# A change to a kernel

A Trainium2 kernel in Tile. Each change is traced through the code before it is run; then its result is given, and at the end why.

## The inputs

From the reference program:

~~~python
D_MODEL = 1024
BATCH = 1
SEQ = 512
DEPTH = 2
WINDOWS = (128, 512, 2048)
DILATIONS = (1, 4, 16)
N_GROUPS = 3
HEADS_PER_GROUP = 8
HEAD_DIM = 128
N_ATTN_HEADS = N_GROUPS * HEADS_PER_GROUP
ATTN_OUT_WIDTH = HEADS_PER_GROUP * HEAD_DIM
QKV_WIDTH = N_GROUPS * 3 * HEADS_PER_GROUP * HEAD_DIM
NUM_BUCKETS = 32
MAX_DISTANCE = 2048
LRU_WIDTH = D_MODEL
LRU_BLOCKS = 4
LRU_BLOCK_WIDTH = LRU_WIDTH // LRU_BLOCKS
LRU_CONV_WIDTH = 4
LRU_C = 8.0
D_FF = 3 * D_MODEL
FFN_CONV_WIDTH = 3
RMS_EPS = 1e-6
NEG_INF = -1e30
N_ATTN_LAYERS = (DEPTH + 1) // 2
N_LRU_LAYERS = DEPTH // 2
kernel_name = "hybrid_dilated_attn_rglru_convffn"
_drawn_inputs = setup_inputs
def setup_inputs(seed: int = 0) -> dict:
    key = jax.random.key(seed)
    ks = jax.random.split(key, 32)
    f32 = jnp.float32
    nrm = lambda k, shape, s: jax.random.normal(k, shape, f32) * s
    gain = lambda k: 1.0 + 0.05 * jax.random.normal(k, (DEPTH, D_MODEL), f32)
    a_target = jax.random.uniform(ks[20], (N_LRU_LAYERS, LRU_WIDTH), f32, 0.9, 0.999)
    p = a_target ** (1.0 / LRU_C)
    lam = jnp.log(p) - jnp.log1p(-p)
    return {
        "x": nrm(ks[0], (BATCH, SEQ, D_MODEL), 1.0),
        "norm_mix_pre": gain(ks[1]),
        "norm_mix_post": gain(ks[2]),
        "norm_ffn_pre": gain(ks[3]),
        "norm_ffn_post": gain(ks[4]),
        "rel_bias": nrm(ks[5], (NUM_BUCKETS, N_ATTN_HEADS), 0.5),
        "attn_w_qkv": nrm(ks[6], (N_ATTN_LAYERS, D_MODEL, QKV_WIDTH), D_MODEL ** -0.5),
        "attn_w_o": nrm(ks[7], (N_ATTN_LAYERS, ATTN_OUT_WIDTH, D_MODEL), ATTN_OUT_WIDTH ** -0.5),
        "lru_w_in": nrm(ks[8], (N_LRU_LAYERS, D_MODEL, 2 * LRU_WIDTH), D_MODEL ** -0.5),
        "lru_conv_w": nrm(ks[9], (N_LRU_LAYERS, LRU_CONV_WIDTH, LRU_WIDTH), LRU_CONV_WIDTH ** -0.5),
        "lru_conv_b": nrm(ks[10], (N_LRU_LAYERS, LRU_WIDTH), 0.02),
        "lru_ga_w": nrm(ks[11], (N_LRU_LAYERS, LRU_BLOCKS, LRU_BLOCK_WIDTH, LRU_BLOCK_WIDTH), LRU_BLOCK_WIDTH ** -0.5),
        "lru_ga_b": nrm(ks[12], (N_LRU_LAYERS, LRU_BLOCKS, LRU_BLOCK_WIDTH), 0.02),
        "lru_gx_w": nrm(ks[13], (N_LRU_LAYERS, LRU_BLOCKS, LRU_BLOCK_WIDTH, LRU_BLOCK_WIDTH), LRU_BLOCK_WIDTH ** -0.5),
        "lru_gx_b": nrm(ks[14], (N_LRU_LAYERS, LRU_BLOCKS, LRU_BLOCK_WIDTH), 0.02),
        "lru_lambda": lam,
        "lru_w_out": nrm(ks[15], (N_LRU_LAYERS, LRU_WIDTH, D_MODEL), LRU_WIDTH ** -0.5),
        "ffn_w_up": nrm(ks[16], (DEPTH, D_MODEL, 2 * D_FF), D_MODEL ** -0.5),
        "ffn_conv_w": nrm(ks[17], (DEPTH, FFN_CONV_WIDTH, 2 * D_FF), FFN_CONV_WIDTH ** -0.5),
        "ffn_conv_b": nrm(ks[18], (DEPTH, 2 * D_FF), 0.02),
        "ffn_w_down": nrm(ks[19], (DEPTH, D_FF, D_MODEL), D_FF ** -0.5),
    }
def setup_inputs(seed=0):
    import zlib
    import numpy as np
    out = dict(_drawn_inputs(seed))
    spreads = {}
    factors = {'lru_ga_b': 28.589, 'lru_gx_b': 8.0}
    for name, (base, spread) in spreads.items():
        noise = np.random.default_rng([zlib.crc32(name.encode()), seed]).standard_normal(out[name].shape)
        drawn = base * np.exp(spread * noise) if base else spread * noise
        out[name] = __import__('jax').numpy.asarray(drawn.astype(out[name].dtype))
    for name, factor in factors.items():
        out[name] = (out[name] * factor).astype(out[name].dtype)
    return out
~~~

## The kernel

This version passes the check below. Parts that the changes do not touch are left out, as marked.

~~~python
import math
from contextlib import ExitStack
import numpy as np
import concourse.bass as bass
import concourse.tile as tile
from concourse import mybir
from concourse.masks import make_identity
from concourse._compat import with_exitstack
F32 = mybir.dt.float32
F32R = mybir.dt.float32r
I32 = mybir.dt.int32
AF = mybir.ActivationFunctionType
ALU = mybir.AluOpType
AX = mybir.AxisListType
P = 128
S = 512
D = 1024
KD = D // P
HEADS = 8
HD = 128
D_FF = 3 * D
EPS = 1e-6
NEG = -1e30
BUCKETS = 32
MAX_DISTANCE = 2048
SCALE = HD**-0.5
TOE = 384
W_UNITS = 8
RAW_BUFS = 2
SLOTS = {"gate": 1, "pair": 2}
CHAINS = {"first": 0, "sum": 0, "first1": 1, "add1": 1, "sum1": 1}
GEN_BUFS = 29
TOE_BUFS = 2
CP_PAD = 8
WARM = 14
PAIRS = [(0, None), (1, None), (3, 2), (5, 4), (7, 6), (9, 8), (10, None), (11, None)]
WIDE_STEPS = (1, 2, 2, 2)
TOKEN_PACE = (1, 1, 1, 1, 1, 1, 1, 1)
SHORT_ORDER = [
    ([0, 1], [0, 1, 2]), ([0], [3]), ([2, 3], [0]), ([1], [3]), ([2, 3], [1]), ([2], [2, 3]), ([3], [2, 3]),
]
LAST_ORDER = [
    ([0, 1], [0, 1, 2]), ([2], [0]), ([0], [3]), ([1], [3]), ([3], [0]), ([2, 3], [1]), ([2], [2, 3]), ([3], [2, 3]),
]
VALUE_STEPS = [("l", 1, 1), ("l", 2, 0), ("l", 2, 1), ("l", 3, 0), ("l", 3, 1), ("s", 0, 0)]
VALUE_STEPS += [("s", 0, 2), ("s", 0, 3), ("s", 1, 0), ("s", 1, 1), ("s", 1, 2), ("s", 1, 3)]
def _bucket(dist):
    max_exact = BUCKETS // 2
    d = np.maximum(dist, 1).astype(np.float64)
    large = max_exact + (
        np.log(d / max_exact) / np.log(MAX_DISTANCE / max_exact) * (BUCKETS - max_exact)
    ).astype(np.int32)
    large = np.minimum(large, BUCKETS - 1)
    return np.where(dist < max_exact, dist, large).astype(np.int32)
# ... lines 55 to 58 left out
    rows = [
        np.where((n0 >= 0) & (n0 <= 128), _bucket(np.clip(n0, 0, 128)), BUCKETS),
        np.where((n1 >= 0) & (n1 <= 127), _bucket(np.clip(n1, 0, 127) * 4), BUCKETS),
        np.where((n1 >= 0) & (n1 <= 127) & (n1 % 4 == 0), _bucket(np.clip(n1, 0, 127) // 4 * 16), BUCKETS),
    ]
# ... lines 64 to 103 left out
):
    nc = tc.nc
    ctx.enter_context(tc.manual_schedule())
    cp = ctx.enter_context(tc.tile_pool(name="cp", bufs=1))
    twice = cp.tile([P, CP_PAD], F32, tag="pad", name="pad")
    htp = ctx.enter_context(tc.tile_pool(name="htp", bufs=1))
    wp = ctx.enter_context(tc.tile_pool(name="wp", bufs=W_UNITS))
    gp = ctx.enter_context(tc.tile_pool(name="gp", bufs=GEN_BUFS))
    sp = ctx.enter_context(tc.tile_pool(name="sp", bufs=8))
    pp = ctx.enter_context(tc.tile_pool(name="pp", bufs=8, space=bass.MemoryType.PSUM))
    dp = ctx.enter_context(tc.tile_pool(name="dp", bufs=1, space=bass.MemoryType.DRAM))
    uid = [0]
    def nm(s):
        uid[0] += 1
        return f"{s}{uid[0]}"
    def gen(dt=F32, s="g"):
        return gp.tile([P, 512], dt, tag="g", name=nm(s))
    def psum(s="ps"):
        return pp.tile([P, 512], F32, tag="ps", name=nm(s))
    def small(cols, s="s"):
        return sp.tile([P, cols], F32, tag=f"s{cols}", name=nm(s))
    mm = nc.tensor.matmul
    ident = cp.tile([P, P], F32, tag="ident", name="ident")
    make_identity(nc, ident)
    xs_sb = []
    def load_x(t, cuts=1, src=None):
        xt = htp.tile([P, D], F32, tag="x", name=nm("x"), bufs=8)
        n = D // cuts
        for i in range(cuts):
            c = slice(i * n, (i + 1) * n)
            nc.sync.dma_start(xt[:, c], (x[0, t * P : (t + 1) * P, :] if src is None else src)[:, c])
        return xt
    def gains(*srcs, eng=nc.gpsimd):
        g = cp.tile([P, 2, D], F32, tag="gain", name=nm("gain"))
        for i, (src, layer) in enumerate(srcs):
            row = src[layer]
            eng.dma_start(g[:, i, :], bass.AP(tensor=row.tensor, offset=row.offset, ap=[[0, P], [1, D]]))
        return [g[:, i, :] for i in range(2)]
    def split(hi, lo, raw):
        nc.scalar.activation(hi, raw, AF.Copy)
        nc.vector.tensor_tensor(lo, raw, hi.bitcast(F32), op=ALU.subtract)
    plan = []
    state = {"dma": 0, "cv": 0, "live": 0, "next": 0, "read": 0, "rows": False, "hold": False, "slots": 4}
    raws, units, pieces = {}, {}, []
    sides, first_tiles = [], []
    total = {"busy": [False, False], "open": True, "sum": None}
    def parts_of(kind, raw):
        if kind == "feat":
            return [raw[:, :, m * P : (m + 1) * P] for m in range(2)]
        if kind in CHAINS and not kind.startswith("sum"):
            return []
        if kind == "duo":
            return [raw[:, 4 * i : 4 * i + 4, :] for i in range(2)]
        if kind == "value" or kind in CHAINS and raw.shape[2] == 512:
            return [raw[:, 2 * i : 2 * i + 2, :] for i in range(2)]
        if kind in SLOTS:
            return raw
        if kind == "rows":
            return [raw[:, i : i + 1, :] for i in range(2)]
        return [raw]
    def pump(limit=2, now=False):
        for _ in range(limit):
            while not pieces and state["cv"] < state["dma"]:
                i = state["cv"]
                pieces.extend((i, j, u) for j, u in enumerate(parts_of(plan[i][0], raws.pop(i))))
                state["cv"] += 1
            if pieces and state["live"] < W_UNITS:
                i, j, raw = pieces.pop(0)
                last = not pieces
                hi, lo = (
                    wp.tile([P] + list(raw.shape[1:]), F32R, tag=t, name=nm("w" + t)) for t in ("hi", "lo")
                )
                if i < 2 or now:
                    low_parts()
                    h = raw.shape[1] // 2
                    cuts = [(slice(None), slice(0, h)), (slice(None), slice(h, 2 * h))]
                    if raw.shape[1] == 1:
                        cuts = [(slice(None), slice(0, 1), slice(n, n + 512)) for n in (0, 512)]
                    for c in cuts:
                        split(hi[c], lo[c], raw[c])
                    if last:
                        done_reading(i)
                else:
                    nc.scalar.activation(hi, raw, AF.Copy)
                    low_parts()
                    late.append((i, j, lo, raw, hi, last))
                units[i, j] = (hi, lo)
                state["live"] += 1
            loads()
    late = []
    def low_parts():
        for i, _, lo, raw, hi, last in late:
            nc.vector.tensor_tensor(lo, raw, hi.bitcast(F32), op=ALU.subtract)
            if last:
                done_reading(i)
        late.clear()
    def done_reading(i):
        kind = plan[i][0]
        if kind in CHAINS:
            total["busy"][CHAINS[kind]] = False
        elif kind in SLOTS:
            state["slots"] += SLOTS[kind]
        else:
            state["read"] += 1
    def loads():
        while state["dma"] < len(plan):
            kind = plan[state["dma"]][0]
            if kind in CHAINS:
                full = total["busy"][CHAINS[kind]] or not total["open"]
            elif kind in SLOTS:
                full = state["slots"] < SLOTS[kind]
            else:
                full = state["dma"] - state["read"] >= RAW_BUFS
            if full:
                break
            load()
    def add_up(i, kind, cols, srcs):
        first, n = kind.startswith("first"), CHAINS[kind]
        if total["sum"] is None:
            total["sum"] = cp.tile([P, 512 // cols, 4, cols], F32, tag="gain", name=nm("sum"))
        part = total["sum"][:, n]
        at = 0
        for src, m in srcs:
            dst = part[:, :, at : at + m]
            if first:
                nc.sync.dma_start(dst, src)
            else:
                nc.gpsimd.dma_start(dst, src, accum_op=ALU.add)
            at += m
        raws[i] = part
        total["busy"][n] = kind.startswith("sum")
        state["read"] += 1
        state["dma"] += 1
    def load():
        i = state["dma"]
        kind, kd, cols, srcs = plan[i]
        if kind in CHAINS:
            return add_up(i, kind, cols, srcs)
        if kind in SLOTS:
            n = SLOTS[kind]
            raw = [htp.tile([P, kd // n, cols], F32, tag="x", name=nm("raw"), bufs=8) for _ in range(n)]
            state["read"] += 1
            state["slots"] -= n
        else:
            raw = wp.tile([P, kd, cols], F32, tag="raw", name=nm("raw"), bufs=RAW_BUFS)
        at = 0
        for src, n in srcs:
            if kind == "pair":
                for k in range(n):
                    nc.sync.dma_start(raw[k], src[:, k : k + 1, :])
            elif kind == "gate":
                nc.sync.dma_start(raw[0][:, at : at + n, :], src)
            elif i < 2:
                for k in (0, 2):
                    nc.sync.dma_start(raw[:, k : k + 2, :], src[:, k : k + 2, :])
            else:
                nc.sync.dma_start(raw[:, :, at : at + n] if kind in ("value", "duo", "one") else raw[:, at : at + n, :], src)
            at += n
        raws[i] = raw
        state["dma"] += 1
    def chunk():
        i = state["next"]
        state["next"] += 1
        return i
    def take(i, j):
        while (i, j) not in units:
            before = state["live"]
            pump(1, True)
            if before == state["live"]:
                low_parts()
                loads()
                pump(1, True)
            assert before != state["live"], (i, j, plan[i][0], state, total["busy"], total["open"])
        if any((i, j) == key[:2] for key in late):
            low_parts()
        return units[i, j]
    def done(n=1):
        state["live"] -= n
    def side(steps, delay=1, late=False):
        sides.append([delay, steps, late])
    def tick():
        run_sides(False)
        if not state["hold"]:
            pump(1 if state["live"] >= W_UNITS - 2 else 2)
        if state["rows"]:
            low_parts()
            loads()
        run_sides(True)
    def run_sides(late):
        for s in list(sides):
            if s[2] != late:
                continue
            s[0] -= 1
            if s[0] <= 0:
                try:
                    s[0] = next(s[1])
                except StopIteration:
                    sides.remove(s)
    def drain():
        while sides:
            tick()
    def w_cols(w, c0):
        plan.append(("feat", KD, 256, [(w[:, c0 : c0 + 256].rearrange("(k p) c -> p k c", p=P), KD)]))
    def w_value(w, *cuts):
        for i in range(2):
            rows = w[i * 512 : (i + 1) * 512, :]
            plan.append(
                ("value", 4, 512, [(rows[:, c0 : c0 + n].rearrange("(k p) c -> p k c", p=P), n) for c0, n in cuts])
            )
    def w_quarter(kind, w, i, cuts):
        rows = w[i * 512 : (i + 1) * 512, :]
        plan.append(
            (kind, 4, 512, [(rows[:, c0 : c0 + n].rearrange("(k p) c -> p k c", p=P), n) for c0, n in cuts])
        )
    def w_rows(w, r0, kind="rows"):
        plan.append((kind, 2, D, [(w[r0 : r0 + 256, :].rearrange("(k p) c -> p k c", p=P), 2)]))
    PASSES = [(0, 0), (0, 1), (1, 0)]
    def mm3(dst, l, r, start, stop):
        for n, (a, b) in enumerate(PASSES):
            mm(dst, l[a], r[b], start=start and n == 0, stop=stop and n == 2)
    def rms(parts, before=None, after=None):
        ss, b, v, y, q = small(2), small(1), small(1), small(1), small(1)
        for i, h in enumerate(parts):
# ... lines 327 to 340 left out
    def root_table():
        one = small(1)
        nc.scalar.activation(one, ident[:, 0:1], AF.Sqrt)
    def halves(ap):
        return [ap[:, 0:512], ap[:, 512:1024]]
    def new_hT():
        return tuple(htp.tile([P, KD, S], F32R, tag=f"hT{i}", name=nm(f"hT{i}")) for i in range(2))
    def prenorm(t, hT, g, wait):
        xh, gh = halves(xs_sb[t]), halves(g)
        xs = [gen(s="xs") for _ in range(2)]
        def gained(i):
            nc.vector.tensor_tensor(xs[i], xh[i], gh[i], op=ALU.mult)
        y, q = rms(xh, lambda: gained(0), lambda: gained(1))
        for i in range(2):
            nc.vector.tensor_scalar(xs[i], xs[i], y, q, op0=ALU.mult, op1=ALU.mult)
        yield wait
        transposed(t, xs, hT)
    def transposed(t, xs, hT, parts=(0, 1)):
        for i in parts:
            ps = psum("tr")
            for k in range(4):
                nc.tensor.transpose(ps[:, k * P : (k + 1) * P], xs[i][:, k * P : (k + 1) * P], ident)
            ps3 = ps.rearrange("p (k c) -> p k c", k=4)
            hi = hT[0][:, 4 * i : 4 * i + 4, t * P : (t + 1) * P]
            lo = hT[1][:, 4 * i : 4 * i + 4, t * P : (t + 1) * P]
            nc.scalar.activation(hi, ps3, AF.Copy)
            nc.vector.tensor_tensor(lo, ps3, hi.bitcast(F32), op=ALU.subtract)
# ... lines 368 to 399 left out
    def postnorm(t, banks, g, final):
        xh, gh = halves(xs_sb[t]), halves(g)
        u = [gen(s="post") for _ in range(2)]
        def gained(i):
            nc.vector.tensor_tensor(u[i], banks[i], gh[i], op=ALU.mult)
        y, q = rms(banks, lambda: gained(0), lambda: gained(1))
        nc.vector.tensor_tensor(y, y, q, op=ALU.mult)
        for i in range(2):
            nc.vector.scalar_tensor_tensor(xh[i], u[i], y, xh[i], op0=ALU.mult, op1=ALU.add)
            if final:
                nc.sync.dma_start(out[0, t * P : (t + 1) * P, i * 512 : (i + 1) * 512], xh[i])
    def norms(t, banks, post_g, pre_g, hT, spill):
        state["hold"] = t >= 2
        postnorm(t, banks, post_g, hT is None)
        if spill:
            nc.sync.dma_start(spill[t], xs_sb[t])
        if hT is not None:
            yield from prenorm(t, hT, pre_g, 3 if t == 3 else 4)
        if t == 3:
            state["hold"] = False
            total["open"] = True
    def feat(W, hT, dst, n0, n1):
        for k in range(KD):
            mm3(
                dst[:, n0:n1],
                [w[:, k, :] for w in W],
                [h[:, k, n0:n1] for h in hT],
                k == 0,
                k == KD - 1,
            )
    def corner(hT, i, j):
        return lambda a: hT[a][:, 4 * i : 4 * i + 4, j * 256 : (j + 1) * 256]
    def token_sums(hT):
        made = {}
        terms_of = {
            3: [((1, 1), 1), ((0, 1), -1)],
            2: [((0, 0), 1)],
            4: [((1, 0), -1)],
            1: [((0, 1), 1), ((0, 0), -1)],
        }
        def make(pace):
            pace = iter(pace)
            prior, rest = None, []
            for name in (3, 2, 4, 1):
                hi, lo = (htp.tile([P, 4, 256], F32R, tag="x", name=nm("T"), bufs=8) for _ in range(2))
                made[name] = hi, lo
                parts = [(corner(hT, *ij)(x).bitcast(F32), sg) for ij, sg in terms_of[name] for x in range(2)]
                if name in (3, 1):
                    first = parts.pop(0)[0]
                    prior = [first[:, 2 * h : 2 * h + 2] for h in range(2)]
                r = [gen(s="run").rearrange("p (k c) -> p k c", k=2) for _ in range(2)]
                for h in range(2):
                    k = slice(2 * h, 2 * h + 2)
                    a = prior[h]
                    for b, sg in parts:
                        nc.vector.tensor_tensor(r[h], a, b[:, k], op=ALU.add if sg > 0 else ALU.subtract)
                        a = r[h]
                    nc.scalar.activation(hi[:, k], r[h], AF.Copy)
                    for f in rest:
                        f()
                    rest = [
                        lambda k=k, a=a, hi=hi, lo=lo: nc.vector.tensor_tensor(
                            lo[:, k], a, hi[:, k].bitcast(F32), op=ALU.subtract
                        )
                    ]
                    yield next(pace)
                prior = r
            rest[0]()
        return (lambda name: lambda a: made[name][a]), make
    def feat_tiles(n, hT, sink, halves=False, between=None):
        if halves:
            ids = [chunk() for _ in range(n)]
            W = {}
            banks = [psum() for _ in range(2 * n)]
            for hf in range(2):
                for j in range(2 * n):
                    if not hf:
                        W[j] = take(ids[j // 2], j % 2)
                    feat(W[j], hT, banks[j], hf * 256, hf * 256 + 256)
                    if hf:
                        done()
                        sink(j, banks[j])
                    tick()
            return
        for c in range(n):
            i = chunk()
            for m in range(2):
                ps = psum()
                feat(take(i, m), hT, ps, 0, S)
                done()
                sink(2 * c + m, ps)
                tick()
                if between:
                    between()
    def rows_proj(nchunks, act, order, post, pre, spill=None):
        A = {}
        seq = []
        for _, cs in order:
            seq += [k for c in cs for k in (2 * c, 2 * c + 1) if k not in seq]
        def prep(n):
            for k in seq[:n]:
                a = None if k in A else act(k)
                if a:
                    A[k] = a
        def run():
            return rows_run(nchunks, A, prep, seq, order, post, pre, spill)
        return prep, run
    def rows_run(nchunks, A, prep, seq, order, post, pre, spill):
        total.update(open=False, sum=None)
        post_g, pre_g = gains(*[g for g in (post, pre) if g is not None])
        hT = new_hT() if pre is not None else None
        W, banks = {}, {}
        left = {}
# ... lines 513 to 515 left out
        for tiles, chunks in order:
# ... lines 517 to 549 left out
        return hT
    def act_split(srcs):
        def f(k):
            if isinstance(srcs, dict) and k not in srcs:
                return None
            hi, lo = gen(F32R, "ahi"), gen(F32R, "alo")
            split(hi, lo, srcs[k])
            return hi, lo
        return f
    def columns(parts):
        n = sum(c for _, c in parts)
        st = gen(s="st")
        at = 0
        for src, c in parts:
            nc.sync.dma_start(st[at : at + c, :P], src)
            at += c
        ps = psum("cols")
        nc.tensor.transpose(ps[:, :n], st[:n, :P], ident[:n, :n])
        res = cp.tile([P, n], F32, tag=f"cols{n}", name=nm("cols"), bufs=4 if n == 96 else 1)
        nc.vector.tensor_copy(res, ps[:, :n])
        return res
    ffn_cols, lru_cols = {}, []
    def feature_columns():
# ... lines 573 to 580 left out
        c8 = cp.tile([P, 8], F32, tag="c8", name="c8")
# ... lines 582 to 597 left out
        for layer in range(2):
# ... lines 599 to 603 left out
    def ffn(layer, hT, post, pre, spill):
        ca, cc = ffn_cols[layer]
        def conv(ps, j):
            u = gen(s="u")
            nc.scalar.activation(
                u, ps, AF.Identity, scale=cc[:, j : j + 1], bias=cc[:, 48 + j : 49 + j]
            )
            for d, wc in ((1, ca[:, 48 + j : 49 + j]), (2, ca[:, j : j + 1])):
                nc.vector.scalar_tensor_tensor(
                    u[:, d:], ps[:, : S - d], wc, u[:, d:], op0=ALU.mult, op1=ALU.add
                )
            return u
        gv = {}
        def gated(b, ps, j):
            m = b % 2
            if b < 2:
                u = conv(ps, 2 * j + m)
                nc.scalar.activation(u, u, AF.Gelu_apprx_tanh)
                gv[2 * j + m] = u
            else:
                u = conv(ps, 24 + 2 * j + m)
                nc.vector.tensor_tensor(gv[2 * j + m], gv[2 * j + m], u, op=ALU.mult)
        total_of, make = token_sums(hT)
        def sevenths(j):
            outs = {}
            def product(piece, act, *then):
                W = take(*piece)
                q = psum("vq")
                for n in range(2):
                    for k in range(4):
                        mm3(
                            q[:, n * 256 : (n + 1) * 256],
                            [w[:, k, n * P : (n + 1) * P] for w in W],
                            [act(a)[:, k, :] for a in range(2)],
                            k == 0,
                            k == 3,
                        )
                done()
                return q
            def out(p, s, a, q, op):
                if p not in outs:
                    outs[p] = [gen(s="w") for _ in range(2)]
                for n in range(2):
                    c = slice(n * 256, (n + 1) * 256)
                    nc.vector.tensor_tensor(outs[p][n][:, s * 256 : (s + 1) * 256], a[:, c], q[:, c], op=op)
            tt, add, sub = nc.vector.tensor_tensor, ALU.add, ALU.subtract
            c, y = gen(s="c"), gen(s="y")
            duo = chunk()
            q = product((duo, 0), corner(hT, 0, 0))
            nc.scalar.activation(c, q, AF.Copy)
            yield
            chunk()
            q = product((chunk(), 0), total_of(3))
            tt(y, c, q, op=add)
            yield
            q = product((duo, 1), corner(hT, 1, 0))
            out(0, 0, c, q, add)
            yield
            chunk()
            chunk()
            q = product((chunk(), 0), total_of(2))
            tt(y, q, y, op=sub)
            tt(c, q, c, op=sub)
            yield
            q = product((chunk(), 0), total_of(4))
            out(1, 0, y, q, sub)
            yield
            q = product((chunk(), 0), corner(hT, 1, 1))
            tt(c, q, c, op=sub)
            yield
            chunk()
            q = product((chunk(), 0), total_of(1))
            out(1, 1, y, q, add)
            out(0, 1, c, q, sub)
            def ends():
                for p in range(2):
                    for n in range(2):
                        gated(2 * n + p, outs[p][n], j)
                        yield 3
            side(ends())
        order = [([0, 1, 2, 3], range(9)), ([0], range(9, 12)), ([1], range(9, 12))]
        order += [([2, 3], [9]), ([2], [10, 11]), ([3], [10, 11])]
        prep, run = rows_proj(12, act_split(gv), order, post, pre)
        for j, wide in PAIRS:
            if j == 11:
                prep(3)
            if j == 1:
                side(make(TOKEN_PACE))
            steps = sevenths(wide) if wide else None
            at = iter(WIDE_STEPS if wide else (0, 0, 0, 0))
            def sink(b, ps):
                gated(b, ps, j)
            def between():
                for _ in range(next(at)):
                    next(steps, None)
                    tick()
            feat_tiles(2, hT, sink, j == 0, between)
        for t in range(4):
            xs_sb[t] = load_x(t, src=spill[t])
        return run()
    def attention(hT, post, pre, spill):
        e_sb = gen(s="e")
        back = cp.tile([P, P], F32, tag="back", name="back")
        res2 = cp.tile([P, 8], F32, tag="res", name="res")
        res, block = res2[:, 0:4], res2[:, 4:8]
        rowv = [dp.tile([8, TOE], F32, name=f"rowv{g}") for g in range(3)]
        skew = [dp.tile([8, P, TOE], F32, name=f"skew{g}") for g in range(3)]
        def biases():
            rb = cp.tile([BUCKETS + 1, 24], F32, tag="rb", name="rb")
# ... lines 713 to 734 left out
        def toeplitz(dst, g, h, n):
            o = skew[g].offset + h * P * TOE + 127
            nc.gpsimd.dma_start(dst, bass.AP(tensor=skew[g].tensor, offset=o, ap=[[TOE - 1, P], [1, n]]))
        vrows = {}
        st0 = cp.tile([P, 4, 2, 8], F32, tag="st0", name="st0")
        o0 = []
        def qk(ps, scale, permute):
            o = gen(s="qk")
            dst = o.rearrange("p (r u) -> p r u", r=4) if permute else o
            src = ps.rearrange("p (u r) -> p r u", r=4) if permute else ps
            if scale is not None:
                nc.scalar.activation(dst, src, AF.Copy, scale=scale)
            else:
                nc.vector.tensor_copy(dst, src)
            return o
        def values(vs):
# ... lines 751 to 753 left out
            for t in range(4):
# ... lines 755 to 757 left out
                for u in range(4):
                    W = take(ids[u // 2], u % 2)
# ... lines 760 to 781 left out
        def product(banks, act):
            i = chunk()
            for j in range(2):
                W = take(i, j)
                for u in range(2):
                    for k in range(2):
                        for n, (a, b) in enumerate(PASSES):
                            mm(
                                banks[u],
                                act(a)[:, 2 * j + k, u * P : (u + 1) * P],
                                W[b][:, k, :],
                                start=(j, k, n) == (0, 0, 0),
                                stop=(j, k, n) == (1, 1, 2),
                            )
                done()
        def value_steps(p0):
            vds = [dp.tile([S, 512], F32, name=f"vrows{p0 + i}") for i in range(2)]
            vrows.update({p0: vds[0], p0 + 1: vds[1]})
            def two():
                return [psum("vq") for _ in range(2)]
            def out(p, s, tiles):
                for u in range(2):
                    t = 2 * s + u
                    nc.sync.dma_start(vds[p][t * P : (t + 1) * P, :], tiles[u])
            def each(dst, a, b, op):
                for u in range(2):
                    nc.vector.tensor_tensor(dst[u], a[u], b[u], op=op)
            def steps():
                q = two()
                c = [gen(s="c") for _ in range(2)]
# ... lines 812 to 850 left out
        def by_residue(vd, vs):
            for r in range(4):
                o = gen(s="vp")
                nc.sync.dma_start(o, vd.rearrange("(u r) c -> r u c", r=4)[r])
                vs.append(o)
        def qk_sink(q, k, permute):
            def f(b, ps):
                (q if b % 4 < 2 else k).append(qk(ps, SCALE if b % 4 < 2 else None, permute))
            return f
        def vtile(vs, t, part):
            return vs[t][:, part * P : (part + 1) * P]
        def scores(dst, ps, bias, mx):
            nc.vector.tensor_tensor_reduce(
                dst, ps, bias, scale=1.0, scalar=3 * NEG, op0=ALU.add, op1=ALU.max, accum_out=mx
            )
        def local(h, hh, q, k, v):
            T = gp.tile([P, 256], F32, tag="toe", name=nm("toe"), bufs=TOE_BUFS)
            toeplitz(T, 0, h, 256)
            L = [gen(s="L") for _ in range(2)]
# ... lines 870 to 912 left out
            od = dp.tile([P, 512], F32, name=f"o0d{h}")
            nc.sync.dma_start(od, o)
            o0.append(od)
        def strided(h, hh, qks, v, ahead=None):
# ... lines 917 to 921 left out
            def exps(L, neg, gi):
                for r in range(4):
                    c = slice(r * P, (r + 1) * P)
                    nc.scalar.activation(
                        L[:, c], L[:, c], AF.Exp, bias=neg[:, r : r + 1],
                        accum_out=s12[:, 4 * gi + r : 4 * gi + r + 1],
                    )
            for gi in range(2):
                q, k = qks[gi]
                T = gp.tile([P, 256], F32, tag="toe", name=nm("toe"), bufs=TOE_BUFS)
# ... lines 932 to 936 left out
                L = gen(s="L")
# ... lines 938 to 1013 left out
        def regroup():
# ... lines 1015 to 1025 left out
            st1 = cp.tile([P, 2, 8, 4], F32, tag="st1", name="st1")
            nc.vector.tensor_copy(st1.rearrange("p s h r -> p (s h r)"), pst[:, :64])
            st1_box.append(st1)
        total_of, make = token_sums(hT)
        build = biases()
        next(build)
        def one(g):
            yield next(g)
        def value_all():
            side(make([1] * 8), late=True)
            yield
            yield from value_steps(0)
            yield from value_steps(2)
        steps = value_all()
        def step(*at):
            if at in VALUE_STEPS:
                next(steps, None)
                tick()
# ... lines 1044 to 1060 left out
        prep, run = rows_proj(4, act_split(oT), LAST_ORDER, post, pre, spill)
# ... lines 1062 to 1091 left out
    def lru(hT, post, pre, spill):
        cl, c8 = lru_cols
        xb, xs = [], []
        def conv(ps, j):
            u = gen(s="xb")
            nc.scalar.activation(u, ps, AF.Identity, scale=cl[:, 24 + j : 25 + j], bias=cl[:, 32 + j : 33 + j])
            for d in (1, 2, 3):
                wc = cl[:, (3 - d) * 8 + j : (3 - d) * 8 + j + 1]
                nc.vector.scalar_tensor_tensor(
                    u[:, d:], ps[:, : S - d], wc, u[:, d:], op0=ALU.mult, op1=ALU.add
                )
            hi, lo = gen(F32R, "xhi"), gen(F32R, "xlo")
            split(hi, lo, u)
            xb.append(u)
            xs.append((hi, lo))
        hs, rs, gb = [], {}, []
        def gates(n):
            W = take(chunk(), 0)
# ... lines 1110 to 1150 left out
        def gate(j):
            if j < len(hs) and j < len(gb):
                nc.vector.tensor_tensor(hs[j], hs[j], gb[j], op=ALU.mult)
        def gate_out(j2):
            def f(m, ps):
                u = gen(s="gb")
                nc.scalar.activation(u, ps, AF.Gelu_apprx_tanh)
                gb.append(u)
                gate(len(gb) - 1)
            feat_tiles(1, hT, f)
# ... lines 1161 to 1169 left out
        prep, run = rows_proj(4, act_split(hs), SHORT_ORDER, post, pre, spill)
# ... lines 1171 to 1176 left out
    def quarters(p0):
        def q(kind, i, f):
            return kind, qkv, i, [(g * 3 * D + 2 * D + (p0 + f) * 256, 256) for g in (1, 2)]
        return [
            [q("value", 0, 0), q("value", 1, 0)],
            [q("first", 0, 0), q("sum", 0, 1)],
            [q("sum", 1, 1)],
            [q("sum", 1, 0)],
            [q("value", 1, 1)],
            [q("first", 0, 1), q("sum", 1, 1)],
        ]
    parts = iter(quarters(0) + quarters(2))
    def value_part(*at):
        if at in VALUE_STEPS:
            for q in next(parts):
                w_quarter(*q)
    def quarters_of(w, j, part):
        def q(kind, i, f, rows=512):
            srcs = [w[i * 512 : i * 512 + rows, g * D_FF + j * 256 + f * P :][:, :P] for g in range(2)]
            plan.append((kind, rows // P, 256, [(r.rearrange("(k p) c -> p k c", p=P), P) for r in srcs]))
        if part == 0:
            q("duo", 0, 0, 1024)
            q("first", 0, 0)
            q("sum", 0, 1)
            return
        q("first1", 0, 0)
        q("add1", 0, 1)
        q("sum1", 1, 1)
        q("one", 1, 1)
        q("sum1", 1, 0)
        q("first", 0, 1)
        q("sum", 1, 1)
    for hp in range(4):
        if hp % 2 == 0:
            w_value(qkv, (2 * D + hp * 256, 512))
        for j in range(2):
            w_cols(qkv, j * D + hp * 256)
            value_part("l", hp, j)
    for hp in range(4):
        for c, (g, j) in enumerate(((1, 0), (1, 1), (2, 0), (2, 1))):
            w_cols(qkv, g * 3 * D + j * D + hp * 256)
            value_part("s", hp, c)
    for c in range(4):
        w_rows(attn_w_o[0], c * 256)
    for layer in range(2):
        if layer:
            lru_parts = [("x", 0), ("x", 1), ("x", 2), ("g", 0), ("x", 3), ("g", 1), ("g", 2), ("g", 3)]
            for kind, n in lru_parts + [("b", n) for n in range(4)]:
                if kind == "g":
                    plan.append(("gate", 4, 256, [(w[0, n].rearrange("(k p) c -> p k c", p=P), 2) for w in (lru_ga_w, lru_gx_w)]))
                else:
                    w_cols(w_in, n * 256 + (D if kind == "b" else 0))
            for c in range(4):
                w_rows(lru_w_out[0], c * 256, "pair")
        for j, wide in PAIRS:
            w_cols(ffn_w_up[layer], j * 256)
            if wide:
                quarters_of(ffn_w_up[layer], wide, 0)
            w_cols(ffn_w_up[layer], D_FF + j * 256)
            if wide:
                quarters_of(ffn_w_up[layer], wide, 1)
        for c in range(12):
            w_rows(ffn_w_down[layer], c * 256)
    def warm_up():
        one, ps = gen(F32R, "one"), psum("warm")
        nc.vector.memset(one.bitcast(F32), 1.0)
        for _ in range(WARM):
            mm(ps, one[:, :P], one, start=True, stop=True)
    hT = new_hT()
    warm_up()
    root_table()
    xs_sb.append(load_x(0, 2))
    g = gains((norm_mix_pre, 0), eng=nc.sync)[0]
    load()
    for t in range(1, 4):
# ... lines 1252 to 1274 left out
    spills = [[dp.tile([P, D], F32, name=f"xd{i}{t}") for t in range(4)] for i in range(2)]
    hT = attention(hT, (norm_mix_post, 0), (norm_ffn_pre, 0), spills[0])
    hT = ffn(0, hT, (norm_ffn_post, 0), (norm_mix_pre, 1), spills[0])
    hT = lru(hT, (norm_mix_post, 1), (norm_ffn_pre, 1), spills[1])
    ffn(1, hT, (norm_ffn_post, 1), None, spills[1])
    drain()
_INS = [
# ... lines 1282 to 1285 left out
def kernel(**inputs):
# ... lines 1287 to 1294 left out
    for name, value in [(n, inputs[n]) for n in _INS] + list(consts.items()):
        a = _np.ascontiguousarray(value)
        arrays[f"in_{name}_dram"] = a
        args.append(nc.dram_tensor(f"in_{name}_dram", a.shape, _mybir.dt.from_np(a.dtype), kind="ExternalInput").ap())
    args.append(nc.dram_tensor("out_0_dram", (1, S, D), _mybir.dt.float32, kind="ExternalOutput").ap())
# ... lines 1300 to 1304 left out
~~~

## The check

Each version is built for the chip and then run in the instruction-level simulator with its race detector on. The run must end, and the outputs must be finite and agree with the reference within bounds. A version can fail by a data race, a semaphore race, a deadlock, NaN or inf, wrong values, a read of memory that it has not written, or a refusal by the build. The simulator fills memory that was never written with NaN and refuses most reads of bytes that still belong to an earlier tile. Tile gives a tile its slot at its first write; tiles of one tag take their slots in the order in which the code first writes them, while other ready work may be reordered; a deadlock over slots is found when the kernel is built.

## Change 1, to the kernel above

~~~diff
--- before.py
+++ after.py
@@ -28,12 +28,11 @@
 W_UNITS = 8
 RAW_BUFS = 2
 SLOTS = {"gate": 1, "pair": 2}
-CHAINS = {"first": 0, "sum": 0, "first1": 1, "add1": 1, "sum1": 1}
 GEN_BUFS = 29
 TOE_BUFS = 2
 CP_PAD = 8
 WARM = 14
-PAIRS = [(0, None), (1, None), (3, 2), (5, 4), (7, 6), (9, 8), (10, None), (11, None)]
+PAIRS = [([0, 1], False), ([2, 3], True), ([4, 5], True), ([6, 7], True), ([8, 9], True), ([10, 11], False)]
 WIDE_STEPS = (1, 2, 2, 2)
 TOKEN_PACE = (1, 1, 1, 1, 1, 1, 1, 1)
 SHORT_ORDER = [
@@ -146,15 +145,23 @@
     state = {"dma": 0, "cv": 0, "live": 0, "next": 0, "read": 0, "rows": False, "hold": False, "slots": 4}
     raws, units, pieces = {}, {}, []
     sides, first_tiles = [], []
-    total = {"busy": [False, False], "open": True, "sum": None}
+    total = {"open": True, "sum": None}
+    finished, after = set(), {}
     def parts_of(kind, raw):
         if kind == "feat":
             return [raw[:, :, m * P : (m + 1) * P] for m in range(2)]
-        if kind in CHAINS and not kind.startswith("sum"):
+        if kind == "first":
             return []
-        if kind == "duo":
-            return [raw[:, 4 * i : 4 * i + 4, :] for i in range(2)]
-        if kind == "value" or kind in CHAINS and raw.shape[2] == 512:
+        if kind == "left":
+            total["left"] = raw
+            return [raw[:, 0:4, :]]
+        if kind == "right":
+            low_parts()
+            left, both = total["left"], sum_tile(256)
+            nc.vector.tensor_tensor(both[:, 0], left[:, 0:4, :], raw[:, 0:4, :], op=ALU.add)
+            nc.vector.tensor_tensor(both[:, 1], raw[:, 0:4, :], raw[:, 4:8, :], op=ALU.add)
+            return [both[:, 0], left[:, 4:8, :], raw[:, 4:8, :]]
+        if kind == "value" or kind == "sum" and raw.shape[2] == 512:
             return [raw[:, 2 * i : 2 * i + 2, :] for i in range(2)]
         if kind in SLOTS:
             return raw
@@ -181,6 +188,7 @@
                         cuts = [(slice(None), slice(0, 1), slice(n, n + 512)) for n in (0, 512)]
                     for c in cuts:
                         split(hi[c], lo[c], raw[c])
+                    finished.add((i, j))
                     if last:
                         done_reading(i)
                 else:
@@ -192,24 +200,23 @@
             loads()
     late = []
     def low_parts():
-        for i, _, lo, raw, hi, last in late:
+        for i, j, lo, raw, hi, last in late:
+            finished.add((i, j))
             nc.vector.tensor_tensor(lo, raw, hi.bitcast(F32), op=ALU.subtract)
             if last:
                 done_reading(i)
         late.clear()
     def done_reading(i):
         kind = plan[i][0]
-        if kind in CHAINS:
-            total["busy"][CHAINS[kind]] = False
-        elif kind in SLOTS:
+        if kind in SLOTS:
             state["slots"] += SLOTS[kind]
-        else:
-            state["read"] += 1
+        elif kind not in ("left", "sum", "kept"):
+            state["read"] += 1 + (kind == "right")
     def loads():
         while state["dma"] < len(plan):
             kind = plan[state["dma"]][0]
-            if kind in CHAINS:
-                full = total["busy"][CHAINS[kind]] or not total["open"]
+            if kind in ("first", "sum", "kept"):
+                full = after.get(state["dma"], None) not in finished or not total["open"]
             elif kind in SLOTS:
                 full = state["slots"] < SLOTS[kind]
             else:
@@ -217,27 +224,27 @@
             if full:
                 break
             load()
-    def add_up(i, kind, cols, srcs):
-        first, n = kind.startswith("first"), CHAINS[kind]
+    def sum_tile(cols):
         if total["sum"] is None:
             total["sum"] = cp.tile([P, 512 // cols, 4, cols], F32, tag="gain", name=nm("sum"))
-        part = total["sum"][:, n]
+        return total["sum"]
+    def add_up(i, kind, cols, srcs):
+        part = sum_tile(cols)[:, int(kind == "kept")]
         at = 0
         for src, m in srcs:
             dst = part[:, :, at : at + m]
-            if first:
+            if kind == "first":
                 nc.sync.dma_start(dst, src)
             else:
                 nc.gpsimd.dma_start(dst, src, accum_op=ALU.add)
             at += m
         raws[i] = part
-        total["busy"][n] = kind.startswith("sum")
         state["read"] += 1
         state["dma"] += 1
     def load():
         i = state["dma"]
         kind, kd, cols, srcs = plan[i]
-        if kind in CHAINS:
+        if kind in ("first", "sum", "kept"):
             return add_up(i, kind, cols, srcs)
         if kind in SLOTS:
             n = SLOTS[kind]
@@ -257,7 +264,7 @@
                 for k in (0, 2):
                     nc.sync.dma_start(raw[:, k : k + 2, :], src[:, k : k + 2, :])
             else:
-                nc.sync.dma_start(raw[:, :, at : at + n] if kind in ("value", "duo", "one") else raw[:, at : at + n, :], src)
+                nc.sync.dma_start(raw[:, :, at : at + n] if kind == "value" else raw[:, at : at + n, :], src)
             at += n
         raws[i] = raw
         state["dma"] += 1
@@ -273,7 +280,7 @@
                 low_parts()
                 loads()
                 pump(1, True)
-            assert before != state["live"], (i, j, plan[i][0], state, total["busy"], total["open"])
+            assert before != state["live"], (i, j, plan[i][0], state, total["open"])
         if any((i, j) == key[:2] for key in late):
             low_parts()
         return units[i, j]
@@ -302,8 +309,11 @@
     def drain():
         while sides:
             tick()
-    def w_cols(w, c0):
-        plan.append(("feat", KD, 256, [(w[:, c0 : c0 + 256].rearrange("(k p) c -> p k c", p=P), KD)]))
+    def w_added(w, r0, c0, behind):
+        plan.append(("sum", 4, 256, [(w[r0 : r0 + 512, c0 : c0 + 256].rearrange("(k p) c -> p k c", p=P), 256)]))
+        after[len(plan) - 1] = behind
+    def w_cols(w, c0, kind="feat"):
+        plan.append((kind, KD, 256, [(w[:, c0 : c0 + 256].rearrange("(k p) c -> p k c", p=P), KD)]))
     def w_value(w, *cuts):
         for i in range(2):
             rows = w[i * 512 : (i + 1) * 512, :]
@@ -614,15 +624,14 @@
                 )
             return u
         gv = {}
-        def gated(b, ps, j):
-            m = b % 2
+        def gated(b, ps, k):
+            u = conv(ps, k if b < 2 else 24 + k)
             if b < 2:
-                u = conv(ps, 2 * j + m)
                 nc.scalar.activation(u, u, AF.Gelu_apprx_tanh)
-                gv[2 * j + m] = u
+            if k in gv:
+                nc.vector.tensor_tensor(gv[k], gv[k], u, op=ALU.mult)
             else:
-                u = conv(ps, 24 + 2 * j + m)
-                nc.vector.tensor_tensor(gv[2 * j + m], gv[2 * j + m], u, op=ALU.mult)
+                gv[k] = u
         total_of, make = token_sums(hT)
         def sevenths(j):
             outs = {}
@@ -648,56 +657,53 @@
                     nc.vector.tensor_tensor(outs[p][n][:, s * 256 : (s + 1) * 256], a[:, c], q[:, c], op=op)
             tt, add, sub = nc.vector.tensor_tensor, ALU.add, ALU.subtract
             c, y = gen(s="c"), gen(s="y")
-            duo = chunk()
-            q = product((duo, 0), corner(hT, 0, 0))
+            left, right = chunk(), chunk()
+            q = product((left, 0), corner(hT, 0, 0))
             nc.scalar.activation(c, q, AF.Copy)
             yield
-            chunk()
-            q = product((chunk(), 0), total_of(3))
+            q = product((right, 0), total_of(3))
             tt(y, c, q, op=add)
             yield
-            q = product((duo, 1), corner(hT, 1, 0))
+            q = product((right, 1), corner(hT, 1, 0))
             out(0, 0, c, q, add)
             yield
-            chunk()
-            chunk()
             q = product((chunk(), 0), total_of(2))
             tt(y, q, y, op=sub)
             tt(c, q, c, op=sub)
             yield
-            q = product((chunk(), 0), total_of(4))
+            q = product((right, 2), total_of(4))
             out(1, 0, y, q, sub)
             yield
             q = product((chunk(), 0), corner(hT, 1, 1))
             tt(c, q, c, op=sub)
             yield
-            chunk()
             q = product((chunk(), 0), total_of(1))
             out(1, 1, y, q, add)
             out(0, 1, c, q, sub)
             def ends():
                 for p in range(2):
                     for n in range(2):
-                        gated(2 * n + p, outs[p][n], j)
+                        gated(0, outs[p][n], 2 * (j + p) + n)
                         yield 3
             side(ends())
         order = [([0, 1, 2, 3], range(9)), ([0], range(9, 12)), ([1], range(9, 12))]
         order += [([2, 3], [9]), ([2], [10, 11]), ([3], [10, 11])]
         prep, run = rows_proj(12, act_split(gv), order, post, pre)
-        for j, wide in PAIRS:
-            if j == 11:
-                prep(3)
-            if j == 1:
-                side(make(TOKEN_PACE))
-            steps = sevenths(wide) if wide else None
-            at = iter(WIDE_STEPS if wide else (0, 0, 0, 0))
-            def sink(b, ps):
-                gated(b, ps, j)
+        for js, wide in PAIRS:
+            steps = sevenths(js[0]) if wide else None
+            at = iter(WIDE_STEPS if wide else (0,) * 16)
             def between():
                 for _ in range(next(at)):
                     next(steps, None)
                     tick()
-            feat_tiles(2, hT, sink, j == 0, between)
+            for j in js:
+                if j == 11:
+                    prep(3)
+                if j == 1:
+                    side(make(TOKEN_PACE))
+                def sink(b, ps):
+                    gated(2 if wide else b, ps, 2 * j + b % 2)
+                feat_tiles(1 if wide else 2, hT, sink, j == 0, between)
         for t in range(4):
             xs_sb[t] = load_x(t, src=spill[t])
         return run()
@@ -1186,26 +1192,17 @@
             [q("first", 0, 1), q("sum", 1, 1)],
         ]
     parts = iter(quarters(0) + quarters(2))
+    finished.add(None)
+    chain = []
     def value_part(*at):
         if at in VALUE_STEPS:
             for q in next(parts):
+                if q[0] in ("first", "sum"):
+                    if chain:
+                        after[len(plan)] = chain[-1]
+                    if q[0] == "sum":
+                        chain.append((len(plan), 1))
                 w_quarter(*q)
-    def quarters_of(w, j, part):
-        def q(kind, i, f, rows=512):
-            srcs = [w[i * 512 : i * 512 + rows, g * D_FF + j * 256 + f * P :][:, :P] for g in range(2)]
-            plan.append((kind, rows // P, 256, [(r.rearrange("(k p) c -> p k c", p=P), P) for r in srcs]))
-        if part == 0:
-            q("duo", 0, 0, 1024)
-            q("first", 0, 0)
-            q("sum", 0, 1)
-            return
-        q("first1", 0, 0)
-        q("add1", 0, 1)
-        q("sum1", 1, 1)
-        q("one", 1, 1)
-        q("sum1", 1, 0)
-        q("first", 0, 1)
-        q("sum", 1, 1)
     for hp in range(4):
         if hp % 2 == 0:
             w_value(qkv, (2 * D + hp * 256, 512))
@@ -1228,13 +1225,22 @@
                     w_cols(w_in, n * 256 + (D if kind == "b" else 0))
             for c in range(4):
                 w_rows(lru_w_out[0], c * 256, "pair")
-        for j, wide in PAIRS:
-            w_cols(ffn_w_up[layer], j * 256)
-            if wide:
-                quarters_of(ffn_w_up[layer], wide, 0)
-            w_cols(ffn_w_up[layer], D_FF + j * 256)
-            if wide:
-                quarters_of(ffn_w_up[layer], wide, 1)
+        w_up = ffn_w_up[layer]
+        for js, wide in PAIRS:
+            if not wide:
+                for j in js:
+                    w_cols(w_up, j * 256)
+                    w_cols(w_up, D_FF + j * 256)
+                continue
+            a, b = (j * 256 for j in js)
+            w_cols(w_up, D_FF + a)
+            w_cols(w_up, a, "left")
+            w_cols(w_up, b, "right")
+            w_cols(w_up, D_FF + b)
+            w_added(w_up, 512, b, (len(plan) - 2, 0))
+            w_added(w_up, 512, a, (len(plan) - 1, 0))
+            plan.append(("kept", 4, 256, []))
+            after[len(plan) - 1] = (len(plan) - 4, 0)
         for c in range(12):
             w_rows(ffn_w_down[layer], c * 256)
     def warm_up():
~~~

### Trace

1. The diff, in order.
- Constants: `CHAINS` goes. `PAIRS` becomes six entries, four of them wide. `GEN_BUFS = 29` stays.
- `total` loses "busy"; `finished` and `after` appear.
- `parts_of`: "left" gives one piece. "right" writes both halves of the sum tile (tag "gain", [128, 2, 4, 256]) and gives three pieces.
- `pump`, `low_parts`: add to `finished`. `done_reading`: "right" adds 2 to `read`. `loads`: gates "first", "sum", "kept" by `after`.
- `sum_tile`, `add_up`: slot 1 for "kept". `load`: kind names; `take`: the assert message loses `total["busy"]`.
- `w_added`, `w_cols`: new plan entries.
- `gated`: indexed by `k`, multiplies when `k in gv`.
- `sevenths`: new chunk order; `ends` calls `gated(0, ..., 2 * (j + p) + n)`.
- The pair loop: one `sevenths` per two values of j, on gate columns only.
- Plan code: `chain` for attention, seven entries per wide pair.

2. Do chunk numbers agree with the plan? For a pair based at B the plan is B feat, B+1 left, B+2 right, B+3 feat, B+4 sum, B+5 sum, B+6 kept. The consumer takes B in `feat_tiles`. The first step takes B+1 and B+2. The second `feat_tiles` takes B+3, and the steps after it take B+4, B+5 and B+6. `WIDE_STEPS` of 1, 2, 2, 2 makes seven steps for seven products. They agree.

3. Are the operands right? With row half and column half, left,0 is B00 and right,0 is B00+B01. right,1 is B10 and right,2 is B11. B+4 adds rows 512 up of b: B00+B01+B11. B+5 adds the same rows of a, which adds B10. Kept is `both[:, 1]`, B01+B11. These are the seven operands the old chain produced, met by the same totals 3, 2, 4, 1. `outs[p][n]` is now gate feature 2(j+p)+n, as `conv` indexes it. The algebra holds.

4. Do the gates open? `w_added` evaluates its tuple before the append: B+4 waits on (B+2, 0) and B+5 on (B+4, 0). For kept, the length is B+7, so it waits on (B+3, 0). All three are earlier units. `loads` lets left and right occupy both raw buffers; right's last piece returns 2, and B+3 then loads. `add_up` raises both `read` and `dma`. In attention the first chain finds `None`, put there by `finished.add(None)`, and later chains wait on (sum, 1), a unit that exists because that raw has 512 columns. No cycle here.

5. Could "right" write the "gain" slot while the norm gains are live, as it does not test `total["open"]`? Before the first right come four feat chunks, eight units, and then B's pieces. `pump` stops at `W_UNITS` 8, so right is parsed only after FFN units are consumed, past the norms in code. Tile orders the slot's reuse and the accumulating DMAs against the splits. Closed.

6. Can `gv[k]` be read half made? Wide pairs store the value tile first, and `ends` multiplies by the gelu later. `prep(3)` reads k = 0, 1, 2. Tiles 0 and 1 come from the narrow pair; k = 2 also belongs to j = 1, narrow. k = 19 is multiplied last, and its chunk 9 is outside the first `range(9)`. The readers in `rows_run` are partly left out; nothing printed reads it early.

7. Does the "g" tag still fit in 29 slots? Old code first, at the last four tiles. After pair (9, 8), `gv` holds 0..15, 18, 19: 18 tiles, with four `outs`. Call the tick after the seventh step T1. `side` starts with delay 1, so the first `gated` runs at T1, and `yield 3` puts the others at T4, T7 and T10. j = 10 takes T2 to T5. `prep(3)` comes next, then j = 11: its first gate sink before T6, its second before T7.

8. Old live set when the third `gated` at T7 starts: `gv` 0..23 without 17, 23 tiles, minus 0, 1, 2 whose only remaining reader was `split`: 20. Six hi and lo tiles of `prep`: 26. Two unread `outs`: 28. The new `u`: 29. It fits with none spare.

9. New live set at the same place. Pair (8, 9) has stored value tiles 16, 17, 18, 19, so `gv` has 20 when `ends` starts. T1 and T4 each take a temporary `u`, release one `outs` tile, and release `u` after the multiply. After T4: 20, plus 20 and 21 from j = 10, makes 22 `gv` and two `outs`, 24. `prep(3)` adds six and releases three: 27. The gate sinks of j = 11 add 22 and 23: 29.

10. Then T7 runs `gated(0, outs[1][0], 18)`. `conv` begins with `u = gen(s="u")` and an activation writing it. That is a thirtieth tile. `outs[1][0]` is released only after this `conv` has read it, the shift instructions included; `outs[1][1]` is read at T10, behind it.

11. Could another holder free a slot meanwhile? The 21 `gv` tiles are first read by later splits, whose hi and lo need slots after this `u` in the tag's order. The six prepared tiles are read by row matmuls for all four token tiles, eight PSUM banks under the first `order` entry. The two value tiles of j = 11 each hold a `ps` bank, released by a `conv` whose own `u` stands behind the stuck one. So six banks are left, and tile 3 cannot finish its reads of the prepared tiles. The exact `rows_run` lines are left out, but the order list and eight-bank pool are printed. Even reordered ready work leaves the circle closed.

12. Earlier peaks: in pair (8, 9), 20 `gv`, four `outs`, c, y and one `u` make 27, which fits. So the first shortage is in step 10, in layer 0's FFN.

13. Forecast: operands, gates and plan order hold. The decisive point is the thirtieth live tile of tag "g" against `GEN_BUFS = 29`, caused by value tile 17 now being live while its old counterpart was not. The wait should be a cycle over slots, certain on every schedule and found at build time. The remaining doubt lies in the omitted `rows_run` lines.

Verdict before the run: it deadlocks (chance of passing: 10 in 100).

### Result

The version deadlocked.

~~~text
DeadlockException: Deadlock detected!
Tile gain1593_8808 (needed by I-8809, InstDMACopy from kernel.py::139) is waiting for a slot of tag 'gain' of pool 'cp' (bufs=1); all of that tag's slots are held by gain1235_6817.
Tile raw1221_6737 (needed by I-6738, InstDMACopy from kernel.py::267) is waiting for a slot of tag 'raw' of pool 'wp' (bufs=2); all of that tag's slots are held by raw1195_6573, raw1205_6649.
Tile u1218_6727 (needed by I-6728, InstActivation from kernel.py::618) is waiting for a slot of tag 'g' of pool 'gp' (bufs=29); all of that tag's slots are held by ahi1206_6651, ahi1208_6655, ahi1210_6659, alo1207_6652, alo1209_6656, alo1211_6660, u1015_5234, u1031_5348, u1036_5405, u1046_5505, u1065_5620, u1082_5740, u1087_5797, u1097_5897, u1116_6012, u1133_6132, u1138_6189, u1148_6289, u1167_6404, u1188_6530, u1192_6564, u1213_6688, u1217_6722, u961_4832, u975_4947, u984_5016, u997_5125, w1160_6367, w1161_6368.
Tile acc1245_6848 (needed by I-6850, InstMatmult from kernel.py::333) is waiting for a slot of tag 'ps' of pool 'pp' (bufs=8); all of that tag's slots are held by acc1239_6824, acc1240_6825, acc1241_6832, acc1242_6833, acc1243_6840, acc1244_6841, ps1222_6739, ps1226_6773.
If the tiles on a line above must be live at the same time, raise bufs= for their tag or give some of them another tag.
  line 1306, in kernel: with _tile.TileContext(nc) as tc:
~~~

## Why change 1 failed

Another version passed the same check. Against the failing version (the hunks that bear on the fault; 10 others are left out):

~~~diff
--- before.py
+++ after.py
@@ -684,7 +686,7 @@
                 for p in range(2):
                     for n in range(2):
                         gated(0, outs[p][n], 2 * (j + p) + n)
-                        yield 3
+                        yield 2
             side(ends())
         order = [([0, 1, 2, 3], range(9)), ([0], range(9, 12)), ([1], range(9, 12))]
         order += [([2, 3], [9]), ([2], [10, 11]), ([3], [10, 11])]
~~~

The deciding rule comes from the message and the code: tag `g` has 29 slots, and a tile that waits for one of them closes a cycle when every slot can be freed only by instructions behind that wait.

The change defers wide gate tiles in `ends`: value tiles enter `gv` at once, while the `outs` tiles wait behind `yield 3`. After pair (8, 9) the `gated` calls fall on ticks 1, 4, 7 and 10. At the seventh tick `prep(3)` and both gate sinks of j = 11 have already run. Live then are `gv[3]` to `gv[23]`, 21 tiles; three `ahi` and three `alo`; and `outs[1]`, two tiles. That is 29, matching the listed 21 `u`, six `ahi`/`alo` and `w1160`, `w1161`. The third `gated` needs `u1218`, a thirtieth.

`w1160` is freed only after that `conv` reads it, and the prepared tiles only by row matmuls that wait for `ps` banks. The `ps` line is the other side of that circle; the `gain` and `raw` lines are likely consequences.

The starting kernel also had `yield 3`, but its third call stored `gv[17]` as its own new `u`, so it peaked at exactly 29.

The repair is `yield 2`: the calls fall on ticks 1, 3, 5 and 7. The third precedes `prep(3)`; the fourth meets 28 live tiles and takes the 29th. This cures the shortage, with no slot spare.

On a chip. The build stops while the instructions are being ordered, so no program exists and nothing reaches a chip.

The trace in hindsight. The forecast was right. Steps 9 and 10 decided it, and their count of 29 plus `u` is the message's list tile for tile. One number is false. Step 12, "20 `gv`, four `outs`, c, y and one `u` make 27": the previous pair's last `gated` falls on its tenth tick, inside pair (8, 9), so its remaining `outs` tile is live too, making 28. That still fits in 29, so the first shortage stays where step 10 put it. Step 11's "The 21 `gv` tiles are first read by later splits" is also false as worded: most were already read by their multiplies, and 18, 19, 22 and 23 are read next by multiplies that need the stuck `u` or one behind it. Their slots still come free only behind the wait, so the circle stays closed.

Step 11 rested partly on the left-out `rows_run`; the message settles it, with six `acc` tiles, `ps1222` and `ps1226` holding the eight banks and `acc1245` waiting. No second fault was named. Steps 3 to 6 are not run in the simulator for this version, which stopped at build; the gates of step 4 did run while the kernel was traced, and the assert in `take` did not trip.

To carry over. When a change alters which results are stored at once and which wait in a delayed side generator, recount the live tiles of the shared tag tick by tick, through the next phase's prefetch, especially where the passing kernel already peaks at the pool's `bufs`.
